# A change to a kernel

A Trainium2 kernel in Tile. Each change is traced through the code before it is run; then its result is given, and at the end why.

## The inputs

From the reference program:

~~~python
D_MODEL = 1024
BATCH = 1
SEQ = 512
DEPTH = 2
GRID_W = 64
CTX_LEN = 256
RWKV_WIDTH = D_MODEL // 2
HEAD_DIM = 64
RWKV_HEADS = RWKV_WIDTH // HEAD_DIM
LORA_W = 64
LORA_A = 64
LORA_G = 128
DECAY_SCALE = 0.606531
GN_EPS = 6.4e-4
RWKV_COLS = 3 * RWKV_WIDTH + 2 * LORA_W + 2 * LORA_A + LORA_G
RWKV_SPLITS = (RWKV_WIDTH, 2 * RWKV_WIDTH, 3 * RWKV_WIDTH, 3 * RWKV_WIDTH + LORA_W, 3 * RWKV_WIDTH + 2 * LORA_W,
               3 * RWKV_WIDTH + 2 * LORA_W + LORA_A, 3 * RWKV_WIDTH + 2 * LORA_W + 2 * LORA_A)
HYENA_WIDTH = D_MODEL // 2
HYENA_COLS = 3 * HYENA_WIDTH
FILTER_BANDS = 16
FILTER_EMB = 1 + 2 * FILTER_BANDS
FILTER_HIDDEN = 64
HYENA_MIN_DECAY = math.log(1e-2) / 1.5
HYENA_MAX_DECAY = math.log(1e-2) / 0.3
GATE_COLS = 2 * D_MODEL
PROJ_COLS = RWKV_COLS + HYENA_COLS + GATE_COLS
N_EXPERTS = 16
N_GROUPS = 4
EXPERTS_PER_GROUP = N_EXPERTS // N_GROUPS
TOP_K = 2
D_EXPERT = D_MODEL
MOE_BLOCK = 128
ALPHA = (2 * DEPTH) ** 0.25
LN_EPS = 1e-5
~~~

The reference program's inputs, by name, type and shape:

~~~text
x: float32 [1, 512, 1024]
c: float32 [1, 1024]
ctx: float32 [1, 256, 1024]
c_ctx: float32 [1024]
w_mod: float32 [2, 1024, 6144]
b_mod: float32 [2, 6144]
w_in: float32 [2, 1024, 5504]
rwkv_mu: float32 [2, 1920]
rwkv_w0: float32 [2, 2, 512]
rwkv_w2: float32 [2, 2, 64, 512]
rwkv_a0: float32 [2, 2, 512]
rwkv_a2: float32 [2, 2, 64, 512]
rwkv_g2: float32 [2, 128, 512]
rwkv_k_k: float32 [2, 512]
rwkv_k_a: float32 [2, 512]
rwkv_r_k: float32 [2, 512]
rwkv_lnx_g: float32 [2, 512]
rwkv_lnx_b: float32 [2, 512]
hy_conv_w: float32 [2, 3, 1536]
hy_conv_b: float32 [2, 1536]
hy_f_w1: float32 [2, 33, 64]
hy_f_b1: float32 [2, 64]
hy_f_w2: float32 [2, 64, 64]
hy_f_b2: float32 [2, 64]
hy_f_w3: float32 [2, 64, 64]
hy_f_b3: float32 [2, 64]
hy_f_wout: float32 [2, 64, 512]
hy_freq: float32 [2, 64]
hy_bias: float32 [2, 512]
w_branch: float32 [2, 2, 512, 1024]
w_out: float32 [2, 1024, 1024]
ln_g: float32 [2, 2, 1024]
ln_b: float32 [2, 2, 1024]
w_router: float32 [1024, 16]
router_bias: float32 [16]
w_gate: float32 [2, 16, 1024, 1024]
w_up: float32 [2, 16, 1024, 1024]
w_down: float32 [2, 16, 1024, 1024]
~~~

## The kernel

This version passes the check below. Parts that the changes do not touch are left out, as marked.

~~~python
import math
from contextlib import ExitStack
import numpy as np
import concourse.bass as bass
from concourse import mybir
F32 = mybir.dt.float32
F32R = mybir.dt.float32r
I32 = mybir.dt.int32
AF = mybir.ActivationFunctionType
ALU = mybir.AluOpType
AX = mybir.AxisListType
PSUM = bass.MemoryType.PSUM
# ... lines 13 to 48 left out
def dft_tables(n, N):
# ... lines 50 to 62 left out
    inv = np.concatenate([re, im], 0)
    fwd = fwd.reshape(n // 128, 128, N).transpose(1, 0, 2)
    inv = inv.reshape(N // 128, 128, n).transpose(1, 0, 2)
    return fwd.astype(np.float32), inv.astype(np.float32)
def shape_constants():
    C = {}
# ... lines 69 to 75 left out
    C["ident"] = np.eye(128, dtype=np.float32)
# ... lines 77 to 87 left out
    for n in (NLAT, NCTX):
# ... lines 89 to 92 left out
        ze.append(np.concatenate([tt[:, None], np.cos(ang), -np.sin(ang)], -1).astype(np.float32).T)
        dist = np.abs(pos - n // 2) * np.float32(2.0 / n)
        deltas = np.abs(np.linspace(math.log(1e-2) / 1.5, math.log(1e-2) / 0.3, 512, dtype=np.float32))
        de.append(np.exp(-dist[:, None] * deltas[None, :]).astype(np.float32).reshape(n // 128, 128, 512))
# ... lines 97 to 100 left out
    r = np.zeros((128, 512), np.float32)
# ... lines 102 to 108 left out
    caps = np.zeros((128, 2, 3, 16), np.float32)
# ... lines 110 to 114 left out
    C["caps"] = caps.reshape(128, -1)
    C["tokid"] = (np.arange(128)[:, None] + 128 * np.arange(6)[None, :]).astype(np.float32)
    return {k: np.ascontiguousarray(v, dtype=np.float32) for k, v in C.items()}
class Rwkv:
    def __init__(self, tc, nc, C, pools, emit_ctx=True):
# ... lines 120 to 149 stand in the diff
        rkk = w.tile([128, 3, 4, 128], F32, name="rkk", tag="rkk")
        nc.sync.dma_start(rkk, C['rkk'][pr])
        rT, kT, kkT = rkk[:, 0], rkk[:, 1], rkk[:, 2]
# ... lines 153 to 164 stand in the diff
            nc.vector.tensor_tensor_scan(cf, C['scan'], tf, 0.0, ALU.mult, ALU.add)
        else:
            nc.vector.tensor_tensor_scan(cf[:, ::-1], C['scan'], tf[:, ::-1], 0.0, ALU.mult, ALU.add)
        P = self.PT[d, i % self.RING]
        o = 1 if d == 0 else 0
        nc.scalar.activation(P[:, :, o:o+64], cum, AF.Exp, scale=-DS/2)
        iP = w.tile([128, 4, 128], F32, name="iP", tag="iP")
        nc.scalar.activation(iP.rearrange("p a (c t) -> p (a c) t", t=64), cum, AF.Exp, scale=DS/2)
        g = w.tile([128, 4, 128], F32, name="g", tag="g")
        for j in range(4):
            nc.scalar.activation(g[:, j, :], ta[:, j, :], AF.Identity, bias=C['ka0'][:, j:j+1], scale=C['ka1'][:, j:j+1])
        an = ta
        nc.gpsimd.tensor_scalar(an, ta, -0.5, -0.5, ALU.mult, ALU.add)
# ... lines 178 to 184 stand in the diff
            return ap if d == 0 else ap[:, :, :, ::-1]
        TT = self.TT[d, i % self.RING]
        T = [TT[:, c] for c in range(2)]
        Pv = P.rearrange("p (j c) t -> p c j t", c=2)
        cjt = lambda ap: ap.rearrange("p j (c t) -> p c j t", t=64)
        rev = slice(None) if d == 0 else slice(None, None, -1)
        po = 0 if d == 0 else 1
        for h in range(2):
            hs = slice(64*h, 64*h+64)
            if emit:
# ... lines 195 to 218 stand in the diff
                pE4 = pE.rearrange("p j (b t) -> p j b t", t=64); pO4 = pO.rearrange("p j (b t) -> p j b t", t=64)
                Ud = U[:, d, c]
                T4 = T[c].rearrange("p j h (b t) -> p j h b t", t=64)
                nc.scalar.copy(Ud[0:64, js, 0:64], pE[0:64, :, 0:64])
                nc.scalar.copy(T[c][64:128, js, 0, 0:64], pE[64:128, :, 0:64])
                nc.scalar.copy(Ud[64:128, js, 64:128], pO[64:128, :, 128:192])
                nc.scalar.copy(T[c][0:64, js, 1, 128:192], pO[0:64, :, 128:192])
                if emit:
                    me = M[:, 1:3].rearrange("p b t -> p (b t)")[:, None, :]; mo = M[:, 0:2].rearrange("p b t -> p (b t)")[:, None, :]
                    nc.vector.tensor_tensor(Ud[0:64, js, 64:192], pE[0:64, :, 64:192], me[0:64].to_broadcast([64, 2, 128]), ALU.mult)
                    nc.vector.tensor_tensor(T[c][64:128, js, 0, 64:192], pE[64:128, :, 64:192], me[64:128].to_broadcast([64, 2, 128]), ALU.mult)
                    nc.vector.tensor_tensor(T[c][0:64, js, 1, 0:128], pO[0:64, :, 0:128], mo[0:64].to_broadcast([64, 2, 128]), ALU.mult)
                    m1 = M[:, None, 1, :]; m0 = M[:, None, 0, :]
                    nc.vector.tensor_tensor(Ud[64:128, js, 0:64], pO[64:128, :, 64:128], m1[64:128].to_broadcast([64, 2, 64]), ALU.mult)
                    nc.vector.tensor_tensor(Ud[64:128, js, 128:192], pO[64:128, :, 0:64], m0[64:128].to_broadcast([64, 2, 64]), ALU.mult)
                else:
                    m0 = M[:, None, 0, :]
                    lo, hi = slice(0, 64), slice(64, 128)
# ... lines 237 to 244 stand in the diff
        ip = pl['inv']
        Uh = U.rearrange("p d c j x -> p (d c j) x")
        tt, stt = nc.vector.tensor_tensor, nc.vector.scalar_tensor_tensor
        cols = C['cols']
# ... lines 249 to 252 left out
        for i in range(2):
            S = ip.tile([128, 16, 32], F32, name="S", tag="S", bufs=2)
            src = fv(flat(Uh), 128 + 32 * i, [(1, 16), (192, 16), (16, 2)])
            nc.vector.transpose(S.rearrange("p t (h a) -> p t h a", a=2), src)
# ... lines 257 to 273 left out
        for b, n in ((4, 2), (8, 1)):
            st, bb = 34 * b, b * b
            for second in range(2):
                for q in range(n):
                    o = q * st
# ... lines 279 to 283 left out
                if second:
                    for q in range(n):
                        nc.vector.tensor_reduce(fv(Xf, q * st + 16 * b, [(16, b), (1, b)]), fv(tmp, q * bb * b, [(bb, b), (b, b), (1, b)]), AX.X, ALU.add)
# ... lines 287 to 295 left out
        W = self.W
        psm = pl['psi']
        half = lambda h: slice(64 * h, 64 * h + 64)
        pw = [psm.tile([128, 16, 16], F32, name="pw", tag=f"psi{h}") for h in range(2)]
        for e in range(2):
            for hc in range(16):
                for h in range(2):
                    q = slice(64 * h + 32 * e, 64 * h + 32 * e + 32)
                    nc.tensor.matmul(pw[h][q, hc], Uh[q, hc, 128 + 32 * e:160 + 32 * e], ZT[q, hc, 0:16], start=True, stop=True)
        for h in range(2):
            nc.scalar.copy(W[half(h), :, 0:16], pw[h][half(h)])
        pz = [psm.tile([128, 16, 16], F32, name="pz", tag=f"psi{h}") for h in range(2)]
        for e in range(2):
            for hc in range(16):
                for h in range(2):
                    q = slice(64 * h + 32 * e, 64 * h + 32 * e + 32)
                    nc.tensor.matmul(pz[h][q, hc], W[q, hc], Z[q, hc, 16:32], start=True, stop=True)
# ... lines 313 to 317 left out
        pw = [psm.tile([128, 16, 32], F32, name="pw", tag=f"psi{h}") for h in range(2)]
        for hc in range(16):
            for h in range(2):
                lo, hi = slice(64 * h, 64 * h + 32), slice(64 * h + 32, 64 * h + 64)
                nc.tensor.matmul(pw[h][hi, hc], Uh[lo, hc, 160:192], ZT[lo, hc], start=True, stop=True)
        for h in range(2):
            lo, hi = slice(64 * h, 64 * h + 32), slice(64 * h + 32, 64 * h + 64)
            nc.scalar.copy(WT[hi], pw[h][hi])
            nc.vector.tensor_copy(Uh[lo, :, 128:160], Z[lo])
            nc.vector.tensor_copy(Uh[hi, :, 160:192], Z[hi])
        pz = [psm.tile([128, 16, 32], F32, name="pz", tag=f"psi{h}") for h in range(2)]
        for hc in range(16):
            for h in range(2):
                lo, hi = slice(64 * h, 64 * h + 32), slice(64 * h + 32, 64 * h + 64)
                nc.tensor.matmul(pz[h][lo, hc], WT[hi, hc], Z[hi, hc], start=True, stop=True)
        for h in range(2):
            lo = slice(64 * h, 64 * h + 32)
            nc.scalar.copy(Uh[lo, :, 160:192], pz[h][lo])
# ... lines 336 to 343 stand in the diff
        nc.sync.dma_start(R[64:128, :, 0, :], V[64:128])
        nc.sync.dma_start(R[0:64, :, 1, :], V[0:64])
    def start(self):
        nc = self.nc
        self.R = {}
        for d, ch in ((0, 0), (1, 3)):
            R = self.pools['R'].tile([128, 4, 2, 64], F32, name=f"R{d}", tag=f"R{d}")
            nc.vector.memset(R[0:64, :, 0, :], 0.0)
            nc.vector.memset(R[64:128, :, 1, :], 0.0)
            self.load_V(d, ch, R)
            self.R[d] = R
# ... lines 355 to 357 left out
    def chain(self, B, step, n):
        nc, C, pl = self.nc, self.C, self.pools
        for d in range(2):
            pos = 2*n + step
            seq = self.order(d)
            chunk = seq[pos]
            c = chunk % 2
# ... lines 365 to 427 stand in the diff
    def __init__(self, tc, A, dbg=None):
        self.tc, self.nc, self.A = tc, tc.nc, A
        self.dbg = dbg or {}
        self.stop = self.dbg.get("stop")
    def hilo(self, hi, lo, src):
        self.nc.scalar.copy(hi, src)
        self.nc.vector.tensor_tensor(lo, src, f32(hi), ALU.subtract)
    def mm3(self, out, lh, ll, rh, rl, first, last):
        mm = self.nc.tensor.matmul
        mm(out, lh, rh, start=first, stop=False)
        mm(out, lh, rl, start=False, stop=False)
        mm(out, ll, rh, start=False, stop=last)
# ... lines 440 to 442 left out
    def run(self):
        with ExitStack() as st:
            self.g = st.enter_context(self.tc.tile_pool(name="glob", bufs=1))
            self.dr = st.enter_context(self.tc.tile_pool(name="dr", bufs=1, space=DRAM))
# ... lines 447 to 455 left out
    def setup(self):
        nc, A = self.nc, self.A
        self.C = C = {}
        for k in ("ident", "maskR", "scan", "cols", "i16", "bones", "sel4", "caps"):
# ... lines 460 to 463 left out
        for l in range(2):
# ... lines 465 to 473 left out
            self.par.append(p)
            self.dpar.append(d)
# ... lines 476 to 493 left out
    def layer(self, l):
# ... lines 495 to 498 left out
        with ExitStack() as st:
            self.mix_st = st.enter_context(ExitStack())
            self.mix = self.mix_st.enter_context(tc.tile_pool(name="mix", bufs=1, side="right"))
            with ExitStack() as s2:
                self.project(l, s2)
            if self.stop == ("B", l):
# ... lines 505 to 509 left out
            with ExitStack() as s2:
                self.merge(l, s2, st)
# ... lines 512 to 515 left out
    def mod(self, l):
        nc, C, A = self.nc, self.C, self.A
        with ExitStack() as st:
            wr = st.enter_context(self.tc.tile_pool(name="mraw", bufs=3))
            wh = st.enter_context(self.tc.tile_pool(name="mhl", bufs=3))
            sm = st.enter_context(self.tc.tile_pool(name="msm", bufs=2))
            ps = st.enter_context(self.tc.tile_pool(name="mps", bufs=2, space=PSUM))
            pt = st.enter_context(self.tc.tile_pool(name="mpt", bufs=1, space=PSUM))
# ... lines 524 to 529 left out
            for n in range(12):
                raw = wr.tile([128, 8, 512], F32, name="raw", tag="raw")
                (nc.sync if n % 2 == 0 else nc.scalar).dma_start(raw, A["w_mod"][l, n])
                acc = ps.tile([4, 512], F32, name="acc", tag="acc")
                for k2 in range(4):
                    hi = wh.tile([128, 2, 512], F32R, name="hi", tag="hi")
                    lo = wh.tile([128, 2, 512], F32R, name="lo", tag="lo")
                    self.hilo(hi, lo, raw[:, 2 * k2:2 * k2 + 2])
                    for i in range(2):
                        k = 2 * k2 + i
                        nc.tensor.matmul(acc, self.c4[:, k, :], hi[:, i], start=(k == 0), stop=False)
                        nc.tensor.matmul(acc[0:2], self.c4[:, k, 0:2], lo[:, i], start=False, stop=(k == 7))
                row = sm.tile([4, 512], F32, name="row", tag="row")
                nc.scalar.copy(row, acc)
# ... lines 544 to 547 left out
            nc.vector.tensor_tensor(m, pm, bm[:, :, None].to_broadcast([128, 48, 2]), ALU.add)
            for b in (8, 32):
                nc.vector.tensor_scalar(m[:, b:b + 8], m[:, b:b + 8], 1.0, None, ALU.add)
            pr = ps.tile([96, 128], F32, name="pr", tag="acc")
            mm_ = sm.tile([128, 2, 48], F32, name="mm_", tag="mm_")
            nc.vector.tensor_copy(mm_, m.rearrange("p b s -> p s b"))
            nc.tensor.transpose(pr, mm_.rearrange("p s b -> p (s b)"), C["ident"])
            rs = sm.tile([96, 128], F32, name="rs", tag="rs")
            nc.vector.tensor_copy(rs, pr)
            nc.sync.dma_start(self.modrow[l].rearrange("s b c -> (s b) c"), rs)
        self.dump(f"d_mod{l}", self.modT[l])
    def project(self, l, st):
        nc, C, A, tc = self.nc, self.C, self.A, self.tc
        par, dpar, m = self.par[l], self.dpar[l], self.modT[l]
        pool = lambda name, bufs, **kw: st.enter_context(tc.tile_pool(name=name, bufs=bufs, **kw))
        xp, xin, wr, wh, sg = pool("xT", 1), pool("xin", 2), pool("braw", 4), pool("bhl", 2), pool("bst", 2)
        ps = pool("bps", 2, space=PSUM)
# ... lines 565 to 574 stand in the diff
            xb = {}
            for tb in tbs:
                xb[tb] = xin.tile([128, 1024], F32, name="xb", tag="xb", bufs=4)
                nc.sync.dma_start(xb[tb], self.xsrc(l, tb))
            n = 128 * len(tbs)
            c0 = 128 * tbs[0]
            for k in range(8):
                p = ps.tile([128, 512], F32, name="pl", tag="pl")
                for i, tb in enumerate(tbs):
                    nc.tensor.transpose(p[:, 128 * i:128 * i + 128], xb[tb][:, 128 * k:128 * k + 128], C["ident"])
# ... lines 585 to 587 left out
        def block(b, ctx):
            raw = wr.tile([128, 8, 128], F32, name="raw", tag="raw")
            (nc.sync if b % 2 == 0 else nc.scalar).dma_start(raw, A["w_in"][l, b])
            hi = wh.tile([128, 8, 128], F32R, name="hi", tag="hi")
            lo = wh.tile([128, 8, 128], F32R, name="lo", tag="lo")
            self.hilo(hi, lo, raw)
            pl = ps.tile([128, 512], F32, name="pl", tag="pl")
            px = ps.tile([128, 256], F32, name="px", tag="px") if ctx else None
            L, X = slice(256, 768), slice(0, 256)
            for k in range(8):
                f, e = k == 0, k == 7
                mm = nc.tensor.matmul
                mm(pl, hi[:, k], xh[:, k, L], start=f, stop=False)
                mm(pl, hi[:, k], xl[:, k, L], start=False, stop=False)
                if ctx:
                    mm(px, hi[:, k], xh[:, k, X], start=f, stop=False)
                    mm(px, hi[:, k], xl[:, k, X], start=False, stop=False)
                mm(pl, lo[:, k], xh[:, k, L], start=False, stop=e)
                if ctx:
                    mm(px, lo[:, k], xh[:, k, X], start=False, stop=e)
            return pl, px
        stt = nc.vector.scalar_tensor_tensor
        def shift(b, pl, px, dst):
            om, mu = dpar[:, b:b + 1], par[:, P_MU + b:P_MU + b + 1]
            nc.scalar.activation(dst[:, 256:768], pl, AF.Identity, scale=om)
            if px is not None:
                nc.scalar.activation(dst[:, 0:256], px, AF.Identity, scale=om)
# ... lines 615 to 617 left out
            for p0, p1 in zip(cuts, cuts[1:]):
                P = slice(p0, p1)
                qd = (a + p0) // 480
                v, d = pl[P], dst[P, 256:768]
# ... lines 622 to 626 left out
                stt(d, v, mu[P], d, ALU.mult, ALU.add)
                if px is not None:
                    v, d = px[P], dst[P, 0:256]
                    v, d = (v[:, 0:255], d[:, 1:256]) if a + p0 < 960 else (v[:, 1:256], d[:, 0:255])
                    stt(d, v, mu[P], d, ALU.mult, ALU.add)
        def conv(h, pl, px, dst):
            cw = lambda i: par[:, P_CW + 12 * i + h:P_CW + 12 * i + h + 1]
            cb = par[:, P_CB + h:P_CB + h + 1]
            for p, a, n in ((pl, 256, 512), (px, 0, 256)):
                if p is None:
                    continue
                nc.scalar.activation(dst[:, a:a + n], p, AF.Identity, scale=cw(1), bias=cb)
                stt(dst[:, a + 1:a + n], p[:, 0:n - 1], cw(0), dst[:, a + 1:a + n], ALU.mult, ALU.add)
                stt(dst[:, a:a + n - 1], p[:, 1:n], cw(2), dst[:, a:a + n - 1], ALU.mult, ALU.add)
        on = self.ctx_on
        T = slice(0 if on else 256, 768)
# ... lines 643 to 645 left out
        for b, dst, fn in ((12, self.lw, AF.Tanh), (13, self.la, None), (14, self.lg, AF.Sigmoid)):
            cx = on or b < 14
            shift(b, *block(b, cx), dst)
            if fn is not None:
                S = slice(0 if cx else 256, 768)
                nc.scalar.activation(dst[:, S], dst[:, S], fn)
        for j in range(4):
# ... lines 653 to 656 left out
            kk, t = st_tile("kk"), st_tile("t0")
            nc.scalar.activation(kk, k, AF.Square, scale=par[:, P_KK + j:P_KK + j + 1])
            for a, n in full:
                p = ps.tile([128, 512], F32, name="pq", tag="pq")
# ... lines 661 to 666 left out
            for i, src in ((0, r), (1, k), (2, kk)):
                q0 = p0 if i == 0 else 0
                nc.sync.dma_start(self.rkk[q0:6, :, i, j, :].rearrange("q p t -> p q t"),
                                  src[:, 128 * q0:768].rearrange("p (q t) -> p q t", t=128))
            tf, tb = st_tile("tf"), st_tile("tb")
# ... lines 672 to 679 stand in the diff
            nc.vector.tensor_tensor(tb[:, T], r[:, T], k[:, T], ALU.mult)
            nc.vector.tensor_tensor(tb[:, T], tb[:, T], tf[:, T], ALU.mult)
            rb = sg.tile([128, 128], F32, name="rb", tag="rb")
            nc.vector.tensor_scalar(rb, C["bones"], par[:, P_RK + j:P_RK + j + 1], None, ALU.mult)
            for a, n in segs:
                p = ps.tile([128, 512], F32, name="pq", tag="pq")
                nc.tensor.matmul(p[:, :n], rb, tb[:, a:a + n], start=True, stop=True)
                nc.vector.tensor_tensor(tf[:, a:a + n], p[:, :n], v[:, a:a + n], ALU.mult)
            a = T.start
            nc.sync.dma_start(self.bvd[2 * j:2 * j + 2, :, a:768].rearrange("h c t -> (h c) t"), tf[:, a:768])
            for rev, dd in ((False, self.Vd), (True, self.Vr)):
                vt = st_tile("vt")
                if rev:
                    vr = st_tile("vr")
                    nc.scalar.copy(vr, v[:, ::-1])
                for a, n in full:
                    p = ps.tile([128, 512], F32, name="pq", tag="pq")
                    for i in range(n // 128):
                        src = (vr if rev else v)[:, a + 128 * i:a + 128 * i + 128]
                        nc.tensor.transpose(p[:, 128 * i:128 * i + 128], src, C["ident"])
                    nc.scalar.copy(vt[:, a:a + n], p[:, :n])
                v4 = vt.rearrange("p (b h c) -> p b h c", h=2, c=64)
                for c2 in range(2):
                    for h in range(2):
                        dst = dd[1 - c2 if rev else c2::2, 64 * (1 - h):64 * (1 - h) + 64, j, :].rearrange("b t c -> t b c")
                        src = v4[64 * c2:64 * c2 + 64, :, h, :]
                        if rev:
                            src = src[:, ::-1]
                        nc.sync.dma_start(dst, src)
        for j in range(4):
# ... lines 710 to 713 left out
            nc.vector.tensor_tensor(z[:, T], uv[:, T], u1[:, T], ALU.mult)
            nc.sync.dma_start(self.zd[j][:, T], z[:, T])
            conv(j, *block(15 + j, on), u0)
            nc.sync.dma_start(self.x0d[j][:, T], u0[:, T])
        for j in range(16):
            gs = st_tile("t0")
            pl, px = block(27 + j, on)
            nc.scalar.activation(gs[:, 256:768], pl, AF.Sigmoid)
            if on:
                nc.scalar.activation(gs[:, 0:256], px, AF.Sigmoid)
            nc.sync.dma_start(self.gd[j][:, T], gs[:, T])
        for nm, src in (("lw", self.lw), ("la", self.la), ("lg", self.lg)):
            self.dump(f"d_{nm}{l}", src)
        for nm, src in (("rkk", self.rkk), ("Vd", self.Vd), ("bvd", self.bvd), ("zd", self.zd), ("x0d", self.x0d), ("gd", self.gd)):
            self.dump(f"d_{nm}{l}", src)
    def xsrc(self, l, tb):
        if l == 0:
            return self.A["ctx"][128 * tb:128 * tb + 128] if tb < 2 else self.A["x"][128 * (tb - 2):128 * (tb - 2) + 128]
        return self.xd[tb]
# ... lines 733 to 740 stand in the diff
                 ka0=dp[:, 31:35], ka1=dp[:, 35:39], Y=self.Y, ident=C["ident"], maskR=C["maskR4"], scan=C["scan"], cols=C["cols"], i16=C["i16"])
        Rwkv(tc, nc, c, pools, emit_ctx=self.ctx_on).run()
        if f"d_Y{l}" in self.A:
            a = 0 if self.ctx_on else 4
            nc.sync.dma_start(self.A[f"d_Y{l}"][:, a:], self.Y[:, a:])
    def merge(self, l, st, outer):
        nc, C, A, tc = self.nc, self.C, self.A, self.tc
# ... lines 748 to 753 left out
        with ExitStack() as s2:
# ... lines 755 to 768 left out
            mg = st.enter_context(tc.tile_pool(name="mg", bufs=1, side="right"))
            mh = mg.tile([128, 8, NTOK], F32R, name="mh", tag="mh")
            ml = mg.tile([128, 8, NTOK], F32R, name="ml", tag="ml")
            wr, wh, sg = pool(s2, "draw", 2), pool(s2, "dhl", 2), pool(s2, "dst", 2)
            ps = pool(s2, "dps", 2, space=PSUM)
            for db in range(8):
                w = wr.tile([128, 2, 4, 128], F32, name="wb", tag="wb")
                nc.sync.dma_start(w, A["w_branch"][l, db])
                hi = wh.tile([128, 2, 4, 128], F32R, name="hi", tag="hi")
                lo = wh.tile([128, 2, 4, 128], F32R, name="lo", tag="lo")
                self.hilo(hi, lo, w)
# ... lines 780 to 783 left out
                for a, n in segs:
                    p = [ps.tile([128, 512], F32, name=f"pb{i}", tag=f"pb{i}") for i in range(2)]
                    for i in range(2):
                        for k in range(4):
                            self.mm3(p[i][:, :n], hi[:, i, k], lo[:, i, k], yh[i][:, k, a:a + n], yl[i][:, k, a:a + n], k == 0, k == 3)
                    S = slice(a, a + n)
# ... lines 790 to 793 left out
        wr, wh, sg, rp = pool(st, "oraw", 2), pool(st, "ohl", 3), pool(st, "ost", 2), pool(st, "orow", 1)
        ps, po = pool(st, "ops", 1, space=PSUM), pool(st, "opo", 6, space=PSUM)
# ... lines 796 to 801 left out
        nc.scalar.dma_start(lng, A["ln_g"][l, 0][None, :].to_broadcast([128, 1024]))
        nc.scalar.dma_start(lnb, A["ln_b"][l, 0][None, :].to_broadcast([128, 1024]))
# ... lines 804 to 809 left out
        for h in range(2):
            H = slice(512 * h, 512 * h + 512)
            p = {tb: po.tile([128, 512], F32, name="po", tag="po") for tb in tbs}
            for q in range(4):
# ... lines 814 to 818 left out
                for tb in tbs:
                    K = slice(128 * tb, 128 * tb + 128)
# ... lines 821 to 827 left out
        for tb in tbs:
# ... lines 829 to 836 left out
            for q in range(2):
                p = ps.tile([128, 4, 128], F32, name="ph", tag="ph")
                for i in range(4):
                    k = 4 * q + i
                    nc.tensor.transpose(p[:, i], h_[:, 128 * k:128 * k + 128], C["ident"])
# ... lines 842 to 867 left out
    def rwkv_out(self, l, st, yh, yl):
        nc, C, tc = self.nc, self.C, self.tc
        par = self.par[l]
        on = self.ctx_on
        sg = st.enter_context(tc.tile_pool(name="fst", bufs=2))
        s1 = st.enter_context(tc.tile_pool(name="fs1", bufs=1))
        ps = st.enter_context(tc.tile_pool(name="fps", bufs=2, space=PSUM))
# ... lines 875 to 878 left out
        Y = self.Y[:, c0:].rearrange("p c j x -> p (c j) x")
# ... lines 880 to 897 left out
                    nc.tensor.transpose(p[:, i], self.Y[:, 4 * cg + i, 2 * jp:2 * jp + 2], C["ident"])
# ... lines 899 to 915 left out
    def hyena(self, l, st, yh, yl):
        nc, C, A, tc = self.nc, self.C, self.A, self.tc
# ... lines 918 to 921 left out
        ps, pz = pool("hps", 2, space=PSUM), pool("hpz", 1, space=PSUM)
# ... lines 923 to 988 left out
                    nc.tensor.transpose(p[:, 128 * j:128 * j + 128], zt[:, j, 128 * b:128 * b + 128], C["ident"])
# ... lines 990 to 1045 left out
    def moe(self, l, st):
        nc, C, A, tc = self.nc, self.C, self.A, self.tc
# ... lines 1048 to 1058 left out
        R = lambda shape, name, dt=F32: rt.tile(shape, dt, name=name, tag=name)
# ... lines 1060 to 1065 left out
        with ExitStack() as s2:
            tp = pool(s2, "rtmp", 1)
            ps = pool(s2, "rps", 1, space=PSUM)
            Q = lambda shape, name: tp.tile(shape, F32, name=name, tag=name)
# ... lines 1070 to 1093 left out
            G = 4 * nb
            hi, lo = Q([128, G, 2], "hi"), Q([128, G, 2], "lo")
# ... lines 1096 to 1196 left out
            od = Q([128, 16], "od")
# ... lines 1198 to 1209 left out
            bk, rw = Q([128, 2, nb], "bk"), Q([128, 2, nb], "rw")
# ... lines 1211 to 1235 left out
        with ExitStack() as s2:
            P = dict(wh=pool(s2, "ehl", 4), x=pool(s2, "ex", 2), a=pool(s2, "ea", 2), pg=pool(s2, "epg", 2, space=PSUM), wr=wr)
# ... lines 1238 to 1249 left out
        with ExitStack() as s2:
# ... lines 1251 to 1258 left out
            for tb in range(b0, 6):
                y = []
                for i in range(2):
                    y.append(sg.tile([128, 1024], F32, name=f"y{i}", tag=f"y{i}"))
# ... lines 1263 to 1273 left out
    def expert(self, l, P, ev, idx, out):
        nc, C, A = self.nc, self.C, self.A
        n = len(idx)
        xh, xl, ah, al = [], [], [], []
        for u in range(n):
            xg = P["x"].tile([128, 1024], F32, name="xg", tag="xg")
            nc.gpsimd.indirect_dma_start(out=xg, out_offset=None, in_=self.hd, in_offset=bass.IndirectOffsetOnAxis(ap=idx[u], axis=0))
            xh.append(P["x"].tile([128, 8, 128], F32R, name="xh", tag="xh", bufs=3))
            xl.append(P["x"].tile([128, 8, 128], F32R, name="xl", tag="xl", bufs=3))
# ... lines 1283 to 1286 left out
                    nc.tensor.transpose(p[:, i], xg[:, 128 * k:128 * k + 128], C["ident"])
                self.hilo(xh[u][:, 4 * q:4 * q + 4], xl[u][:, 4 * q:4 * q + 4], p)
            ah.append(P["a"].tile([128, 8, 128], F32R, name="ah", tag="ah"))
            al.append(P["a"].tile([128, 8, 128], F32R, name="al", tag="al"))
        def chunk(c, lh, ll, tag):
# ... lines 1292 to 1294 left out
            for s in range(4):
                hi = P["wh"].tile([128, 2, 512], F32R, name="hi", tag="hi")
                lo = P["wh"].tile([128, 2, 512], F32R, name="lo", tag="lo")
# ... lines 1298 to 1312 left out
                    nc.tensor.transpose(p[:, i], a[:, 128 * i:128 * i + 128], C["ident"])
# ... lines 1314 to 1360 left out
    arrays, A = {}, {}
    for k, v in {**layout(inputs), **shape_constants()}.items():
        arrays["in_" + k] = v
        A[k] = nc.dram_tensor("in_" + k, v.shape, mybir.dt.from_np(v.dtype), kind="ExternalInput").ap()
# ... lines 1365 to 1369 left out
~~~

## The check

Each version is built for the chip and then run in the instruction-level simulator with its race detector on. The run must end, and the outputs must be finite and agree with the reference within bounds. A version can fail by a data race, a semaphore race, a deadlock, NaN or inf, wrong values, a read of memory that it has not written, or a refusal by the build. The simulator fills memory that was never written with NaN and refuses most reads of bytes that still belong to an earlier tile. Tile gives a tile its slot at its first write; tiles of one tag take their slots in the order in which the code first writes them, while other ready work may be reordered; a deadlock over slots is found when the kernel is built.

## Change 1, to the kernel above

~~~diff
--- before.py
+++ after.py
@@ -120,30 +120,50 @@
         self.tc, self.nc, self.C = tc, nc, C
         self.pools = pools
         self.emit_ctx = emit_ctx
-    RING = 3
-    AHEAD = 2
-    CD = 1
+    RING = 2
+    AHEAD = 1
+    CD = 0
     def setup(self):
-        nc, C = self.nc, self.C
         pool = self.pools['st']
         self.PT, self.TT = {}, {}
         for d in range(2):
             for i in range(self.RING):
-                t = pool.tile([128, 8, 65], F32, name=f"P{d}{i}", tag=f"P{d}{i}")
-                nc.vector.memset(t[:, :, 0 if d == 0 else 64], 1.0)
-                self.PT[d, i] = t
-                t = pool.tile([128, 2, 4, 2, 192], F32, name=f"T{d}{i}", tag=f"T{d}{i}")
-                for c in range(2):
-                    nc.gpsimd.tensor_copy(t[0:64, c, :, 0, 0:64], C['ident'][0:64, None, 0:64].to_broadcast([64, 4, 64]))
-                    nc.gpsimd.tensor_copy(t[64:128, c, :, 1, 128:192], C['ident'][64:128, None, 64:128].to_broadcast([64, 4, 64]))
-                self.TT[d, i] = t
+                self.PT[d, i] = pool.tile([128, 8, 65], F32, name=f"P{d}{i}", tag=f"P{d}{i}")
+                self.TT[d, i] = pool.tile([128, 2, 4, 2, 192], F32, name=f"T{d}{i}", tag=f"T{d}{i}")
         self.W = pool.tile([128, 16, 32], F32, name="W", tag="W")
-        nc.vector.memset(self.W, 0.0)
-    def jit(self, B, d, i):
+        self.Us = [pool.tile([128, 2, 2, 4, 192], F32, name=f"U{i}", tag=f"U{i}") for i in range(self.RING)]
+        self.K2 = [pool.tile([128, 2, 4, 2, 2, 64], F32, name=f"K2{i}", tag=f"K2{i}") for i in range(2)]
+        self.nk2 = 0
+        self.PB, self.SB = [[pool.tile([128, 4, 128], F32, name=f"{n}{d}", tag=f"{n}{d}") for d in range(2)] for n in ("PB", "SB")]
+        for d in range(2):
+            self.fill(d, 0)
+    def fill(self, d, i):
+        nc, C = self.nc, self.C
+        nc.gpsimd.memset(self.PT[d, i][:, :, 0 if d == 0 else 64], 1.0)
+        t = self.TT[d, i]
+        idn = lambda h: C['ident'][64*h:64*h+64, None, None, 64*h:64*h+64].to_broadcast([64, 2, 4, 64])
+        nc.scalar.copy(t[0:64, :, :, 0, 0:64], idn(0))
+        nc.scalar.copy(t[64:128, :, :, 1, 128:192], idn(1))
+        if not self.emit_ctx:
+            nc.gpsimd.memset(t[64:128, :, :, 0, 64:128], 0.0)
+            nc.gpsimd.memset(t[0:64, :, :, 1, 64:128], 0.0)
+    def zeros(self):
+        ms = self.nc.gpsimd.memset
+        for d in range(2):
+            for t in (self.PB[d], self.SB[d]):
+                ms(t[0:64, :, 64:128], 0.0)
+                ms(t[64:128, :, 0:64], 0.0)
+        ms(self.W[:, :, 16:32], 0.0)
+        if not self.emit_ctx:
+            for t in self.Us:
+                ms(t[0:64, :, :, :, 64:128].rearrange("p d c j x -> p (d c j) x"), 0.0)
+                ms(t[64:128, :, :, :, 0:64].rearrange("p d c j x -> p (d c j) x"), 0.0)
+        for t in self.K2:
+            ms(t[64:128, :, :, 0].rearrange("p c j q x -> p (c j) (q x)"), 0.0)
+            ms(t[0:64, :, :, 1].rearrange("p c j q x -> p (c j) (q x)"), 0.0)
+    def front(self, B, d, i):
+        nc, C, pl = self.nc, self.C, self.pools
         pr = B['pr'][d]
-        self._jit(B, d, pr, i)
-    def _jit(self, B, d, pr, i):
-        nc, C, pl = self.nc, self.C, self.pools
         t0 = 128 * pr
         emit = self.emit_ctx or pr >= 2
         w = pl['w']
@@ -153,12 +173,12 @@
         tw = w.tile([128, 4, 128], F32, name="tw", tag="tw")
         ta = w.tile([128, 4, 128], F32, name="ta", tag="ta")
         for (dst, wt, src, b) in ((tw, C['w2'], C['lw'], C['w0h']), (ta, C['a2'], C['la'], C['a0h'])):
-            ps = pl['psm'].tile([128, 4, 128], F32, name="psl", tag="psm")
+            ps = pl['psl'].tile([128, 4, 128], F32, name="psl", tag="psl")
             for j in range(4):
-                nc.tensor.matmul(ps[:, j, :], wt[64*d:64*d+64, 128*j:128*j+128], src[64*d:64*d+64, t0:t0+128], start=True, stop=True)
+                nc.tensor.matmul(ps[:, j, :], wt[:, d, 128*j:128*j+128], src[:, t0:t0+128], start=True, stop=True)
             for j in range(4):
                 nc.scalar.activation(dst[:, j, :], ps[:, j, :], AF.Tanh, bias=b[:, 4*d+j:4*d+j+1], scale=0.5)
-        nc.gpsimd.tensor_scalar(tw, tw, 1.0, None, ALU.add)
+        nc.gpsimd.tensor_scalar(tw, tw, 1.0, 1.0, ALU.mult, ALU.add)
         cum = tw.rearrange("p j (c t) -> p (j c) t", t=64)
         cf = tf = tw.rearrange("p a b -> p (a b)")
         if d == 0:
@@ -178,7 +198,8 @@
         kkiP = w.tile([128, 4, 128], F32, name="kkiP", tag="kkiP")
         nc.gpsimd.tensor_tensor(kkiP, kkT, iP, ALU.mult)
         nc.gpsimd.tensor_tensor(iP, kT, iP, ALU.mult)
-        K2 = pl['k2'].tile([128, 2, 4, 3, 64], F32, name="K2", tag="K2")
+        K2 = self.K2[self.nk2 % len(self.K2)]
+        self.nk2 += 1
         def jct(ap):
             return ap.rearrange("p j (c t) -> p j c t", t=64)
         def od(ap):
@@ -195,24 +216,31 @@
                 nc.vector.tensor_tensor(TT[hs, :, :, h, 64:128], cjt(rT[hs]), Pv[hs, :, :, o:o+64], ALU.mult)
             ko = 128 if h == 0 else 0
             nc.gpsimd.tensor_tensor(TT[hs, :, :, h, ko:ko+64][:, :, :, rev], cjt(kkT[hs]), Pv[hs, :, :, po:po+64], ALU.mult)
-        nc.vector.tensor_tensor(od(K2[:, :, :, 1, :].rearrange("p c j t -> p j c t")), jct(iP), jct(g), ALU.mult)
-        nc.vector.tensor_tensor(od(K2[0:64, :, :, 0, :].rearrange("p c j t -> p j c t")), jct(kkiP)[0:64], jct(an)[0:64], ALU.mult)
-        nc.vector.tensor_tensor(od(K2[64:128, :, :, 2, :].rearrange("p c j t -> p j c t")), jct(kkiP)[64:128], jct(an)[64:128], ALU.mult)
-        U = B['U']
+        lo, hi = slice(0, 64), slice(64, 128)
+        for h, hs, s0, s1 in ((0, lo, 0, 1), (1, hi, 1, 0)):
+            dst = lambda q: od(K2[hs, :, :, h, q, :].rearrange("p c j t -> p j c t"))
+            nc.gpsimd.tensor_tensor(dst(s1), jct(iP)[hs], jct(g)[hs], ALU.mult)
+            nc.gpsimd.tensor_tensor(dst(s0), jct(kkiP)[hs], jct(an)[hs], ALU.mult)
+        B['T'][d], B['P'][d], B['K2'][d] = T, P, K2
+    def back(self, B, d, i):
+        nc, C, pl = self.nc, self.C, self.pools
+        emit = self.emit_ctx or B['pr'][d] >= 2
+        U, T, K2 = B['U'], B['T'][d], B['K2'][d]
+        kE, kO = (slice(0, 64), slice(64, 128)) if i < self.RING else (slice(0, 128), slice(0, 128))
         for c in range(2):
             for jp in range(2):
                 pE = pl['psm'].tile([128, 2, 256], F32, name="pE", tag="psm")
                 pO = pl['psm'].tile([128, 2, 256], F32, name="pO", tag="psm")
                 for jj in range(2):
                     j = 2*jp + jj
-                    lE = K2[0:64, c, j, 0:2, :]; lO = K2[64:128, c, j, 1:3, :]
+                    lE = K2[kE, c, j, 0]; lO = K2[kO, c, j, 1]
                     if emit:
-                        nc.tensor.matmul(pE[:, jj, 0:192], lE, T[c][0:64, j, 0, :], start=True, stop=True)
-                        nc.tensor.matmul(pO[:, jj, 0:192], lO, T[c][64:128, j, 1, :], start=True, stop=True)
+                        nc.tensor.matmul(pE[:, jj, 0:192], lE, T[c][kE, j, 0, :], start=True, stop=True)
+                        nc.tensor.matmul(pO[:, jj, 0:192], lO, T[c][kO, j, 1, :], start=True, stop=True)
                     else:
                         v3 = lambda ap: ap.rearrange("p (b t) -> p b t", t=64)[:, ::2, :]
-                        nc.tensor.matmul(v3(pE[:, jj, 0:192]), lE, v3(T[c][0:64, j, 0, :]), start=True, stop=True)
-                        nc.tensor.matmul(v3(pO[:, jj, 0:192]), lO, v3(T[c][64:128, j, 1, :]), start=True, stop=True)
+                        nc.tensor.matmul(v3(pE[:, jj, 0:192]), lE, v3(T[c][kE, j, 0, :]), start=True, stop=True)
+                        nc.tensor.matmul(v3(pO[:, jj, 0:192]), lO, v3(T[c][kO, j, 1, :]), start=True, stop=True)
                 js = slice(2*jp, 2*jp+2)
                 M = C['maskR'][:, d]
                 b4 = lambda ap: ap.rearrange("p j (b t) -> p j b t", t=64)
@@ -237,8 +265,6 @@
                     for (dst, src, ps_) in ((Ud[0:64, js, 128:192], pE[0:64, :, 128:192], lo), (T[c][64:128, js, 0, 128:192], pE[64:128, :, 128:192], hi),
                                             (T[c][0:64, js, 1, 0:64], pO[0:64, :, 0:64], lo), (Ud[64:128, js, 128:192], pO[64:128, :, 0:64], hi)):
                         nc.vector.tensor_tensor(dst, src, m0[ps_].to_broadcast([64, 2, 64]), ALU.mult)
-        B['T'][d] = T
-        B['P'][d] = P
     def inverse(self, B):
         nc, C, pl = self.nc, self.C, self.pools
         U = B['U']
@@ -336,8 +362,8 @@
     def new(self, n):
         fp = n
         bp = (1 - n) if n < 2 else 5 - (n - 2)
-        U = self.pools['U'].tile([128, 2, 2, 4, 192], F32, name="U", tag="U")
-        return dict(U=U, T={}, P={}, pr=(fp, bp))
+        U = self.Us[n % self.RING]
+        return dict(U=U, T={}, P={}, K2={}, pr=(fp, bp))
     def load_V(self, d, chunk, R):
         nc, C = self.nc, self.C
         V = C['Vr' if d else 'Vd'][chunk]
@@ -365,63 +391,76 @@
             emit = self.emit_ctx or chunk >= 4
             R = self.R[d]; T = B['T'][d][c]; U = B['U'][:, d, c]; P = B['P'][d]
             x = d if self.CD else 0
-            pE = pl['psC'].tile([128, 2, 4, 64], F32, name=f"cE{d}", tag=f"cE{x}")
-            pO = pl['psC'].tile([128, 2, 4, 64], F32, name=f"cO{d}", tag=f"cO{x}")
+            lo, hi = slice(0, 64), slice(64, 128)
+            mm = nc.tensor.matmul
+            pA = pl['psC'].tile([128, 4, 128], F32, name="pA", tag=f"cA{x}")
+            pB = pl['psC'].tile([128, 4, 128], F32, name="pB", tag=f"cB{x}")
             for j in range(4):
-                nc.tensor.matmul(pE[64:128, 0, j], T[:, j, 0, 128:192], R[:, j, 0], start=True, stop=True)
-                nc.tensor.matmul(pO[0:64, 0, j], T[:, j, 1, 0:64], R[:, j, 1], start=True, stop=True)
-            Psb = pl['c'].tile([128, 4, 64], F32, name=f"Ps{d}", tag=f"Ps{d}")
-            nc.scalar.copy(Psb[0:64], pE[64:128, 0])
-            nc.vector.tensor_copy(Psb[64:128], pO[0:64, 0])
+                mm(pA[lo, j, lo], T[:, j, 0, 128:192], R[:, j, 0], start=True, stop=True)
+                mm(pA[hi, j, hi], T[:, j, 1, 0:64], R[:, j, 1], start=True, stop=True)
+            PB, SB = self.PB[d], self.SB[d]
+            nc.scalar.copy(PB[lo, :, lo], pA[lo, :, lo])
+            nc.scalar.copy(PB[hi, :, hi], pA[hi, :, hi])
             last = pos == 11
+            if emit:
+                ts_ = ((slice(0, 128), slice(0, 128)), (slice(64, 192), slice(0, 128)))
+            else:
+                ts_ = ((slice(0, 64), lo), (slice(128, 192), hi))
             for j in range(4):
-                nc.tensor.matmul(pE[0:64, 0, j], U[0:64, j, 128:192], Psb[0:64, j], start=True, stop=True)
-                nc.tensor.matmul(pO[64:128, 0, j], U[64:128, j, 128:192], Psb[64:128, j], start=True, stop=True)
-            SA = pl['c'].tile([128, 4, 64], F32, name=f"SA{d}", tag=f"SA{d}")
-            nc.scalar.copy(SA[0:64], pE[0:64, 0])
-            nc.vector.tensor_copy(SA[64:128], pO[64:128, 0])
-            if emit:
-                eT, oT, eo, oo, eU, oU = slice(0, 128), slice(64, 192), slice(0, 128), slice(0, 128), slice(0, 128), slice(0, 128)
-            else:
-                eT, oT, eo, oo, eU, oU = slice(0, 64), slice(128, 192), slice(0, 64), slice(64, 128), slice(0, 64), slice(64, 128)
+                for h in range(2):
+                    mm(pB[ts_[h][1], j, 64*h:64*h+64], T[:, j, h, ts_[h][0]], R[:, j, h], start=(j == 0 and (h == 0 or not emit)), stop=False, skip_group_check=True)
             for j in range(4):
-                nc.tensor.matmul(pE[eo, 1, j], T[:, j, 0, eT], R[:, j, 0], start=(j == 0), stop=False, skip_group_check=True)
-                nc.tensor.matmul(pO[oo, 1, j], T[:, j, 1, oT], R[:, j, 1], start=(j == 0), stop=False, skip_group_check=True)
+                mm(pA[lo, j], U[:, j, 128:192], PB[:, j], start=True, stop=True)
+            nc.scalar.copy(SB[lo, :, lo], pA[lo, :, lo])
+            nc.scalar.copy(SB[hi, :, hi], pA[lo, :, hi])
             for j in range(4):
-                nc.tensor.matmul(pE[eo, 1, j], U[0:64, j, eU], SA[0:64, j], start=False, stop=(j == 3), skip_group_check=True)
-                nc.tensor.matmul(pO[oo, 1, j], U[64:128, j, oU], SA[64:128, j], start=False, stop=(j == 3), skip_group_check=True)
+                if emit:
+                    mm(pB[:, j], U[:, j, 0:128], SB[:, j], start=False, stop=(j == 3), skip_group_check=True)
+                else:
+                    mm(pB[lo, j, lo], U[:, j, lo], SB[:, j, lo], start=False, stop=False, skip_group_check=True)
+                    mm(pB[hi, j, hi], U[:, j, hi], SB[:, j, hi], start=False, stop=(j == 3), skip_group_check=True)
+            pE, pO = pB[:, :, lo], pB[:, :, hi]
             if not last:
                 Rn = pl['R'].tile([128, 4, 2, 64], F32, name=f"R{d}", tag=f"R{d}")
                 self.load_V(d, seq[pos+1], Rn)
                 li = 64 if d == 0 else 0
                 Pv = P.rearrange("p (j c) t -> p j c t", c=2)[:, :, c, li:li+1]
-                nc.vector.tensor_tensor(Rn[0:64, :, 0, :], pE[0:64, 1], Pv[0:64].to_broadcast([64, 4, 64]), ALU.mult)
-                nc.vector.tensor_tensor(Rn[64:128, :, 1, :], pO[64:128, 1], Pv[64:128].to_broadcast([64, 4, 64]), ALU.mult)
+                nc.vector.tensor_tensor(Rn[0:64, :, 0, :], pE[0:64], Pv[0:64].to_broadcast([64, 4, 64]), ALU.mult)
+                nc.vector.tensor_tensor(Rn[64:128, :, 1, :], pO[64:128], Pv[64:128].to_broadcast([64, 4, 64]), ALU.mult)
                 self.R[d] = Rn
             if emit:
                 Y = C['Y']
                 if chunk in self.seen:
-                    nc.vector.tensor_tensor(Y[64:128, chunk], pE[64:128, 1], Y[64:128, chunk], ALU.add)
-                    nc.vector.tensor_tensor(Y[0:64, chunk], pO[0:64, 1], Y[0:64, chunk], ALU.add)
+                    nc.vector.tensor_tensor(Y[64:128, chunk], pE[64:128], Y[64:128, chunk], ALU.add)
+                    nc.vector.tensor_tensor(Y[0:64, chunk], pO[0:64], Y[0:64, chunk], ALU.add)
                 else:
-                    nc.scalar.copy(Y[64:128, chunk], pE[64:128, 1])
-                    nc.scalar.copy(Y[0:64, chunk], pO[0:64, 1])
+                    nc.scalar.copy(Y[64:128, chunk], pE[64:128])
+                    nc.scalar.copy(Y[0:64, chunk], pO[0:64])
                     self.seen.add(chunk)
     def run(self):
         self.setup()
+        B = {n: self.new(n) for n in range(6)}
+        self.front(B[0], 0, 0)
         self.start()
-        def prep(n):
-            B = self.new(n)
+        for n in range(6):
             for d in range(2):
-                self.jit(B, d, n)
-            self.inverse(B)
-            return B
-        B = {n: prep(n) for n in range(self.AHEAD)}
-        for n in range(6):
-            if n + self.AHEAD < 6:
-                B[n + self.AHEAD] = prep(n + self.AHEAD)
-            for step in range(2):
-                self.chain(B[n], step, n)
+                if d == 0:
+                    self.front(B[n], 1, n)
+                elif n < 5:
+                    self.front(B[n + 1], 0, n + 1)
+                if n == 0 and d == 0:
+                    self.zeros()
+                if n == 0:
+                    for i in range(1, self.RING):
+                        self.fill(d, i)
+                self.back(B[n], d, n)
+                if d == 0 and n:
+                    self.chain2(B[n - 1], n - 1)
+            self.inverse(B[n])
+        self.chain2(B[5], 5)
+    def chain2(self, B, n):
+        for step in range(2):
+            self.chain(B, step, n)
 def f32(ap):
     return ap.bitcast(F32)
 class Kern:
@@ -565,10 +604,12 @@
         self.lw = self.mix.tile([128, NTOK], F32, name="lw", tag="lw")
         self.la = self.mix.tile([128, NTOK], F32, name="la", tag="la")
         self.lg = self.mix.tile([128, NTOK], F32, name="lg", tag="lg")
-        self.w2 = self.mix.tile([128, 512], F32, name="w2", tag="w2")
-        self.a2 = self.mix.tile([128, 512], F32, name="a2", tag="a2")
+        self.w2 = self.mix.tile([128, 2, 512], F32, name="w2", tag="w2")
+        self.a2 = self.mix.tile([128, 2, 512], F32, name="a2", tag="a2")
         for t, k in ((self.w2, "w2"), (self.a2, "a2")):
-            nc.sync.dma_start(t, A[k][l])
+            nc.vector.memset(t, 0.0)
+            for d in range(2):
+                nc.sync.dma_start(t[64 * d:64 * d + 64, d], A[k][l][64 * d:64 * d + 64])
         xh = xp.tile([128, 8, NTOK], F32R, name="xh", tag="xh")
         xl = xp.tile([128, 8, NTOK], F32R, name="xl", tag="xl")
         for s, tbs in ((1, (0, 1)), (0, (2, 3, 4, 5))):
@@ -672,8 +713,8 @@
             for d, dst in ((0, tf), (1, tb)):
                 for a, n in segs:
                     p = ps.tile([128, 512], F32, name="pq", tag="pq")
-                    nc.tensor.matmul(p[:, :n], self.a2[64 * d:64 * d + 64, 128 * j:128 * j + 128],
-                                     self.la[64 * d:64 * d + 64, a:a + n], start=True, stop=True)
+                    nc.tensor.matmul(p[:, :n], self.a2[:, d, 128 * j:128 * j + 128],
+                                     self.la[:, a:a + n], start=True, stop=True)
                     nc.scalar.activation(dst[:, a:a + n], p[:, :n], AF.Tanh, scale=0.5, bias=dpar[:, 23 + 4 * d + j:24 + 4 * d + j])
             nc.gpsimd.tensor_tensor(tf[:, T], tf[:, T], tb[:, T], ALU.add)
             nc.vector.tensor_scalar(tf[:, T], tf[:, T], dpar[:, 35 + j:36 + j], dpar[:, 39 + j:40 + j], ALU.mult, ALU.add)
@@ -733,8 +774,8 @@
     def rwkv(self, l, st):
         nc, C, tc = self.nc, self.C, self.tc
         pool = lambda name, bufs, **kw: st.enter_context(tc.tile_pool(name=name, bufs=bufs, **kw))
-        pools = dict(st=pool("rst", 1), w=pool("rw", 1), c=pool("rc", 1), k2=pool("rk2", 1), U=pool("rU", Rwkv.RING), R=pool("rR", 2), inv=pool("rinv", 1),
-                     psm=pool("rpm", 2, space=PSUM), psi=pool("rpi", 1, space=PSUM), psC=pool("rpC", 1, space=PSUM))
+        pools = dict(st=pool("rst", 1), w=pool("rw", 1), R=pool("rR", 2), inv=pool("rinv", 1),
+                     psm=pool("rpm", 3, space=PSUM), psi=pool("rpi", 1, space=PSUM), psl=pool("rpl", 1, space=PSUM), psC=pool("rpC", 1, space=PSUM))
         self.Y = self.mix.tile([128, 12, 4, 64], F32, name="Y", tag="Y")
         dp = self.dpar[l]
         c = dict(rkk=self.rkk, Vd=self.Vd, Vr=self.Vr, lw=self.lw, la=self.la, w2=self.w2, a2=self.a2, w0h=dp[:, 15:23], a0h=dp[:, 23:31],
~~~

### Trace

1. Hunks in order.
 - Class constants: `RING` 3→2, `AHEAD` 2→1, `CD` 1→0.
 - `setup`, `fill`, `zeros`: persistent tiles P, T, W, `Us`, `K2`, `PB`, `SB` in pool `st`; constant parts are written there.
 - `jit` becomes `front` and `back`; tag `psl` gets its own pool; `wt[:, d]` is contracted over 128 partitions.
 - K2 becomes [128,2,4,2,2,64], written by GpSimd.
 - `back`: partition ranges `kE`, `kO`.
 - `new`: U comes from `self.Us[n % 2]`.
 - `chain`: banks `pA`, `pB`, block-diagonal `PB`, `SB`.
 - `run`: new schedule, `chain2`.
 - `project`: w2, a2 become [128,2,512]. `rwkv`: pools changed.

2. PSUM banks. `psm` has 3 slots of [128,2,256] fp32, 2048 B each. `psi0` and `psi1` take 2, `psl` takes 1, and `cA0` with `cB0` (x = 0 as `CD=0`) take 2. The total is 8, which is exactly the eight 2 KiB banks the Trainium skill's PSUM page gives. It fits.

3. SBUF.
 - In the rwkv phase, T is 12288 B per tile, 6→4 tiles (-24576). P goes from 6 to 4 of 2080 B (-4160). U goes 3→2 of 12288 B (-12288).
 - K2 goes 6144→16384 (+10240). PB/SB take 8192 against 4096 for Ps/SA (+4096). w2 and a2 add 4096. The net is a decrease.
 - In `project` only the 4096 B growth applies; tags of `sg` and `glob` stand in left-out lines, so the total cannot be formed.

4. w2/a2. `nc.vector.memset(t, 0.0)` precedes the two DMAs into `t[64*d:64*d+64, d]`, so half d holds its weights on rows 64d..64d+63 and zeros elsewhere. The full contraction also multiplies zeros by the other half of `src`. Could that half be unwritten? For b = 12 and 13, `cx = on or b < 14` is true, so lw and la get columns 0:768. The product equals the old 64-row one.

5. `fill` timing. `setup` fills (0,0) and (1,0). At n=0, d=0: `front(B[0],1,0)`, `zeros()`, `fill(0,1)`, `back(B[0],0,0)`. At d=1: `front(B[1],0,1)` comes after `fill(0,1)`; then `fill(1,1)`. `front(B[1],1,1)` is at n=1. Every P and T has its ones and identity before its reader. For d=0 the ones sit in column 0 while the activation writes 1..64; for d=1 they sit in column 64 and it writes 0..63. The identity broadcast [64,2,4,64] matches `t[0:64, :, :, 0, 0:64]`.

6. K2 layout. Old `lE` was (kk, k) and old `lO` was (k, kk). New h=0 has s0=0, s1=1, hence (kk, k); h=1 has s0=1, s1=0, hence (k, kk). They match. The operands are SBUF tiles, so GpSimd may take them.
 Slots: fronts run B0d0→0, B0d1→1, B1d0→0, B1d1→1. `back(B[0],0)` reads slot 0 before `front(B[1],0)` rewrites it, and `back(B[0],1)` reads slot 1 before `front(B[1],1)`. The middle trip n=3 repeats this. Tile orders those WARs by tile access history.

7. Full contraction in `back`. For i < 2, `kE` is 0:64 and `kO` is 64:128, so unwritten halves are not read. From i=2 all 128 rows are read, against the zero half of K2: `t[64:128, :, :, 0]` and `t[0:64, :, :, 1]`, both set in `zeros`. NaN times zero would still be NaN, so is T[64:128, j, 0, 0:192] finite?
 With context emitted, trip i-2 wrote columns 0:64 by copy and 64:192 by the masked multiply. Without it, trips 0 and 1 (pr 0, 1) wrote 0:64 and 128:192, and `fill` zeroed 64:128. The mirrored h=1 rows 0:64 follow likewise: 128:192 and 0:64 written, 64:128 zeroed. From n=2, pr is 2..5 in both directions, so `emit` holds and the lower half's column block 64:128 is written by `front`. Closed.

8. Ring of two. Trip n emits `front(n,1)`, `back(n,0)`, `chain2(n-1)`, `front(n+1,0)`, `back(n,1)`, `inverse(n)`. Slot (n+1)%2 of T and P in direction 0 was last used by B[n-1], whose chain is emitted just before; direction 1 is rewritten at trip n+1. U of slot (n+1)%2 is written by `back(n+1,0)`, after `chain2(n-1)`. On the last trip n=5, `elif n < 5` skips the front, then `chain2(B[5], 5)` runs. Each chain follows its own `inverse`.

9. `chain`, first half. `pA[lo, j, lo]` and `pA[hi, j, hi]` equal the old pE[64:128,0] and pO[0:64,0]; each has start and stop. `PB`'s diagonal blocks take them and its other blocks are zero from `zeros`. `mm(pA[lo, j], U[:, j, 128:192], PB[:, j])` then gives columns lo from U's upper rows and columns hi from its lower rows. `SB[hi, :, hi]` reads `pA[lo, :, hi]`, a 64-partition shift such as `Psb[0:64]` from `pE[64:128]` already made. The overwrite of pA waits for both PB copies, since Tile serializes engine pairs on one bank within a tensor.

10. `pB` with emit. Only (j=0, h=0) has start; it writes 128 partitions, so it clears the bits of the whole bank in all four quadrants. The seven others find clear bits and overwrite, as the Trainium skill's PSUM page states. The `U[:, j, 0:128]` product with block-diagonal SB then adds to both column halves. The result equals old pE and pO.

11. `pB` without emit. h=0 goes to rows lo and h=1 to rows hi; both j=0 matmuls have start, on different quadrants, which the PSUM page calls independent. U rows hi × columns 0:64 meet SB zeros and must be finite: `ms(t[64:128, :, :, :, 0:64]...)` writes them, and `t[0:64, ..., 64:128]` serves the other half. Rows lo never receive `stop=True`. Does that matter? The PSUM page says `last_mm` has no observable effect, and the call carries `skip_group_check=True`. The rows read, pE[0:64] and pO[64:128], are exactly those written. This rests on the flag for the simulator's group bookkeeping.

12. W. Only columns 16:32 are zeroed, but `nc.scalar.copy(W[half(h), :, 0:16], ...)` writes the rest before `W[q, hc]` is read, and `zeros` precedes the first inverse. Lines 313 to 317, where WT is formed, are left out.

13. Slots and order. cA0 and cB0 are shared by both directions, but d=0's reads of both need only R, P and Y, never d=1's tiles, so d=1 simply waits. pE and pO need two of three `psm` slots. `w` tiles of bufs=1 end inside `front`. R still has two slots per tag, with `load_V` into Rn while the old R is read. No cycle appears. Row-tiled pE and pO of the early trips go to separate PSUM tiles, so they do not share a bank.

14. Weighing. No certain fault was found. The riskiest new access is the 128-row read of T and K2 from i=2; `zeros` and the middle-block memsets in `fill` close it. Lesser doubts are the unformed space sum in `project` and the group without a stop in step 11. The forecast is a pass.

Verdict before the run: it passes the check (chance of passing: 86 in 100).

### Result

The version passed the check.

## Why change 1 passed

A near version read memory that it had not written, or went out of bounds:

~~~text
RuntimeError: Attempt to read data for psum tensor pB_19956 (id: 888) accessed memory that's potentially conflicting with
  - pd_15989 (line 1319, 
~~~

From that version to this one (the hunks that bear on the fault; 7 others are left out):

~~~diff
--- before.py
+++ after.py
@@ -402,11 +409,15 @@
             for j in range(4):
                 for h in range(2):
-                    mm(pB[ts_[h][1], j, 64*h:64*h+64], T[:, j, h, ts_[h][0]], R[:, j, h], start=(j + h == 0), stop=False, skip_group_check=True)
+                    mm(pB[ts_[h][1], j, 64*h:64*h+64], T[:, j, h, ts_[h][0]], R[:, j, h], start=(j == 0 and (h == 0 or not emit)), stop=False, skip_group_check=True)
             for j in range(4):
                 mm(pA[lo, j], U[:, j, 128:192], PB[:, j], start=True, stop=True)
             nc.scalar.copy(SB[lo, :, lo], pA[lo, :, lo])
-            nc.vector.tensor_copy(SB[hi, :, hi], pA[lo, :, hi])
+            nc.scalar.copy(SB[hi, :, hi], pA[lo, :, hi])
             for j in range(4):
-                mm(pB[:, j], U[:, j, 0:128], SB[:, j], start=False, stop=(j == 3), skip_group_check=True)
+                if emit:
+                    mm(pB[:, j], U[:, j, 0:128], SB[:, j], start=False, stop=(j == 3), skip_group_check=True)
+                else:
+                    mm(pB[lo, j, lo], U[:, j, lo], SB[:, j, lo], start=False, stop=False, skip_group_check=True)
+                    mm(pB[hi, j, hi], U[:, j, hi], SB[:, j, hi], start=False, stop=(j == 3), skip_group_check=True)
             pE, pO = pB[:, :, lo], pB[:, :, hi]
             if not last:
~~~

The easiest place to break is `pB` in `chain` when `emit` is false. There `ts_` sends h=0 to partitions `lo` and h=1 to `hi`, so one matmul cannot open the bank for both halves. The Trainium skill's PSUM page gives the rule: a `first_mm` matmul clears written bits only over the quadrants it writes, and a matmul without it adds where a bit is set.

`start=(j == 0 and (h == 0 or not emit))` starts once in 0–63 and once in 64–127; every later j finds clear bits and overwrites. The second product is also split, so only `pB[lo, j, lo]` and `pB[hi, j, hi]` are touched.

The near version had `start=(j + h == 0)`. Without `emit` that start covers partitions 0–63 only. The h=1 matmuls, and the whole-tile `mm(pB[:, j], U[:, j, 0:128], ...)`, then accumulate in 64–127, where `pB` has never been started. The message says exactly that kind of thing: a read for `pB` meets memory of `pd`, an earlier PSUM tile. Likely the reader is the first h=1 matmul; the message does not name it. No other differing line printed here chooses how `pB` is opened. On a chip, the near version would add onto whatever bits and data were left there (not run).

The trace in hindsight. The forecast was right. Step 11 decided it: it set both j=0 starts on different quadrants, and matched the rows read, `pE[0:64]` and `pO[64:128]`, to the rows written. Step 10 did the same for the `emit` case, with one start over all 128 partitions.

One step is inexact: step 13 says that the d=0 reads of the two banks need only R, P and Y, but the reads of `pA` fill `PB` and `SB`. Those are d=0's own tiles, so its conclusion stands. Step 14 ranks the 128-row read of T and K2 as riskiest, while the near version's run failed at `pB`, which the trace had closed.

The result settles two doubts for the checker: the group on `lo` without `stop=True`, and the unformed space sum in `project`. Step 12 left the lines that form `WT` open.

To carry over. When a PSUM group's matmuls are divided among partition halves, check for each branch that a start reaches every quadrant later accumulated into or read, and that no accumulating matmul covers more than the started part.
